# A change to a kernel

A Trainium2 kernel in Tile. Each change is traced through the code before it is run; then its result is given, and at the end why.

## The reference

~~~python
import numpy as np
def setup_inputs():
    batch, m, k, n = 16, 512, 512, 512
    return {
        "a": np.random.randn(batch, k, m).astype(np.float32),
        "b": np.random.randn(batch, n, k).astype(np.float32),
    }
def reference(a: np.ndarray, b: np.ndarray) -> np.ndarray:
    return np.matmul(a.transpose(0, 2, 1), b.transpose(0, 2, 1)).astype(np.float32)
import numpy as _np_drawn
_drawn = setup_inputs
def setup_inputs():
    _np_drawn.random.seed(27415084)
    return _drawn()
~~~

## The kernel

This version passes the check below.

~~~python
from contextlib import ExitStack
import concourse.bass as bass
import concourse.tile as tile
from concourse import bass_utils, mybir
from concourse.masks import make_identity
from concourse._compat import with_exitstack
@with_exitstack
def kernel_body(
    ctx: ExitStack,
    tc: tile.TileContext,
    a: bass.AP,
    b: bass.AP,
    out: bass.AP,
):
    nc = tc.nc
    P = 128
    B, K, M = a.shape
    _, N, _ = b.shape
    KO = K // P
    KJ = KO // 2
    MO = M // P
    NR = 2 * N // P
    assert B % 2 == 0 and B > 8
    f32 = mybir.dt.float32
    cdt = mybir.dt.bfloat16
    a_v = a.rearrange("b (ki ko) m -> b ki ko m", ko=KO)
    b_v = b.rearrange("(p g) (ni r) k -> p (g ni) r k", g=2, r=NR)
    out_v = out.rearrange("b (mi mo) n -> b mi mo n", mo=MO)
    LOADS = 4
    PAIRS = 3
    OUTS = 5
    LAG = 3
    TAIL = 3
    H = B // 2
    STORED = H - (H - OUTS) + 1
    stored = tc.alloc_semaphore("stored")
    all_stored = nc.sync.alloc_register("all_stored")
    with tc.tile_critical():
        sb = lambda name, shape, dt: ctx.enter_context(nc.sbuf_tensor(name, shape, dt))
        ps = lambda name, shape, dt: ctx.enter_context(nc.psum_tensor(name, shape, dt))
        sem = tc.alloc_semaphore
        a_sb = [sb(f"a_sb{s}", [P, KO, M], f32) for s in range(LOADS)]
        b_sb = [sb(f"b_sb{s}", [P, NR, K], f32) for s in range(PAIRS)]
        o_sb = [sb(f"o_sb{s}", [P, 2, MO, N], f32) for s in range(OUTS)]
        a_bf = [sb(f"a_bf{s}", [P, KO, M], cdt) for s in range(2)]
        b_bf = sb("b_bf", [P, NR, K], cdt)
        bt_sb = [sb(f"bt_sb{s}", [P, KJ, N], f32) for s in range(2)]
        identity = sb("identity", [P, P], f32)
        bt_ps = ps("bt_ps", [P, KJ, NR, P], f32)
        o_ps = [ps(f"o_ps{s}", [P, MO // 2, N], f32) for s in range(2)]
        a_in = [sem(f"a_in{s}") for s in range(LOADS)]
        b_in = [sem(f"b_in{s}") for s in range(PAIRS)]
        o_out = [sem(f"o_out{s}") for s in range(OUTS)]
        turned = sem("turned")
        summed = sem("summed")
        last_go = sem("last_go")
        id_go = sem("id_go")
        bc_go = sem("bc_go")
        bt_go = sem("bt_go")
        ac_go = sem("ac_go")
        od_go = sem("od_go")
        oa_go = sem("oa_go")
        def store(eng, j, part=slice(0, 2)):
            eng.dma_start(
                out_v[2 * j + part.start:2 * j + part.stop].rearrange("b p mo n -> p b mo n"),
                o_sb[j % OUTS][:, part],
            ).then_inc(o_out[j % OUTS] if j + OUTS < H else stored, 16)
        def run_sp(sp):
            for i in range(B):
                for p in ([0] if i == 0 else [(i + 1) // 2] if i % 2 and i + 1 < B else []):
                    if p >= PAIRS:
                        sp.wait_ge(turned, p - PAIRS + 1)
                    sp.dma_start(b_sb[p % PAIRS][:], b_v[p]).then_inc(b_in[p % PAIRS], 16)
                s, use = i % LOADS, i // LOADS
                if use:
                    sp.wait_ge(summed, MO * (i - LOADS) + 1)
                if i % 2 == 0 and i // 2 >= OUTS:
                    sp.wait_ge(o_out[i // 2 % OUTS], 16 * (i // 2 // OUTS))
                sp.dma_start(a_sb[s][:], a_v[i]).then_inc(a_in[s], 16)
            for j in range(H - TAIL, H - 1):
                sp.wait_ge(summed, MO * (2 * j + 2) + 3)
                store(sp, j)
            sp.wait_ge(summed, MO * (B - 1) + 3)
            store(sp, H - 1, slice(0, 1))
            sp.wait_ge(last_go, 3)
            store(sp, H - 1, slice(1, 2))
            sp.reg_mov(all_stored, 16 * STORED)
        def run_pool(pool):
            pool.sem_inc(od_go, 1)
            pool.sem_inc(oa_go, 1)
            pool.memset(identity[:], 0.0).then_inc(id_go, 1)
            pool.wait_ge(id_go, 1)
            pool.affine_select(
                out=identity[:],
                in_=identity[:],
                compare_op=mybir.AluOpType.not_equal,
                fill=1.0,
                base=0,
                pattern=[[-1, P]],
                channel_multiplier=1,
            ).then_inc(id_go, 1)
        def cast_a(act, i):
            s = i % LOADS
            act.wait_ge(a_in[s], 16 * (i // LOADS + 1))
            act.copy(a_bf[i % 2][:], a_sb[s][:]).then_inc(ac_go, 1)
        def copy_out(eng, i, rm, go):
            q = rm if isinstance(rm, int) else rm.stop - 1
            eng.wait_ge(summed, MO * i + q + 1)
            copy = eng.copy if eng is nc.scalar else eng.tensor_copy
            h = q // 2
            p = rm - 2 * h if isinstance(rm, int) else slice(None)
            copy(o_sb[i // 2 % OUTS][:, i % 2, rm, :], o_ps[h][:, p, :]).then_inc(go, 1)
        def run_dve(dve):
            def cast_b(p, h):
                n = 3 if h and p + 1 == H else 1
                r = slice(h * NR // 2, (h + 1) * NR // 2)
                dve.wait_ge(b_in[p % PAIRS], 16 * (p // PAIRS + 1))
                dve.tensor_copy(b_bf[:, r, :], b_sb[p % PAIRS][:, r, :]).then_inc(bc_go, n)
            def turn(p, g):
                if g == 0:
                    dve.wait_ge(turned, p + 1)
                dve.tensor_copy(
                    bt_sb[g][:].rearrange("p j (ni r) -> p j ni r", r=NR),
                    bt_ps[:].rearrange("p j r (g ni) -> p g j ni r", g=2)[:, g],
                ).then_inc(bt_go, 1)
            cast_b(0, 0)
            cast_b(0, 1)
            turn(0, 0)
            for p in range(H):
                if p + 1 < H:
                    cast_b(p + 1, 0)
                copy_out(dve, 2 * p, slice(0, 2), od_go)
                turn(p, 1)
                if p + 1 < H:
                    cast_b(p + 1, 1)
                    copy_out(dve, 2 * p + 1, slice(0, 2), od_go)
                    turn(p + 1, 0)
            copy_out(dve, B - 1, slice(0, 2), last_go)
        def run_act(act):
            cast_a(act, 0)
            for i in range(B - 1):
                cast_a(act, i + 1)
                copy_out(act, i, slice(2, 4), oa_go)
                j, odd = divmod(i - LAG, 2)
                if odd and 0 <= j < H - TAIL:
                    store(act, j)
            copy_out(act, B - 1, 2, last_go)
            copy_out(act, B - 1, 3, last_go)
        def run_pe(pe):
            def take(s, n=1):
                pe.wait_ge(s, n).then_inc(s, -n)
            def turn(h):
                take(bc_go)
                w = b_bf[:].bitcast(f32).rearrange("p r (pk j) -> p r j pk", j=KJ)
                for j in range(KJ):
                    for r in range(h * NR // 2, (h + 1) * NR // 2):
                        last = pe.transpose(bt_ps[:, j, r, :], w[:, r, j, :], identity[:])
                if h:
                    last.then_inc(turned, 1)
            def half(x, h):
                a_r = a_bf[x][:].rearrange("p rk (pm rm) -> p rk rm pm", rm=MO)
                bt_h = bt_sb[x][:].bitcast(cdt).rearrange("p j (n h) -> p j h n", h=2)
                if h == 0:
                    if x == 0:
                        take(bt_go)
                    take(ac_go)
                take((od_go, oa_go)[h])
                for q in range(2):
                    for rk in range(KO):
                        last = pe.matmul(
                            o_ps[h][:, q, :],
                            a_r[:, rk, 2 * h + q, :],
                            bt_h[:, rk // 2, rk % 2, :],
                            start=(rk == 0),
                            stop=(rk == KO - 1),
                        )
                    last.then_inc(summed, 1)
            pe.wait_ge(id_go, 2)
            turn(0)
            turn(1)
            with pe.Fori(0, H) as _i:
                half(0, 0)
                half(0, 1)
                take(bt_go)
                turn(0)
                half(1, 0)
                turn(1)
                half(1, 1)
        run_sp(nc.sync)
        run_pool(nc.gpsimd)
        run_dve(nc.vector)
        run_act(nc.scalar)
        run_pe(nc.tensor)
    nc.sync.wait_ge(stored, nc.sync.snap(all_stored))
_INS = ['a', 'b']
_OUTS = [((16, 512, 512), 'float32')]
def kernel(**inputs):
    import numpy as _np
    import concourse.bacc as _bacc
    import concourse.tile as _tile
    from concourse import mybir as _mybir
    from concourse.bass_utils import run_bass_kernel_spmd as _run
    nc = _bacc.Bacc("TRN2", target_bir_lowering=False, num_devices=1)
    arrays, args = {}, []
    for name in _INS:
        a = _np.ascontiguousarray(inputs[name])
        if a.dtype.kind in "iu":
            a = a.astype(_np.int64)
        arrays[f"in_{name}_dram"] = a
        args.append(nc.dram_tensor(f"in_{name}_dram", a.shape, _mybir.dt.from_np(a.dtype), kind="ExternalInput").ap())
    for i, (shape, dtype) in enumerate(_OUTS):
        dt = _mybir.dt.from_np(_np.dtype(dtype))
        args.append(nc.dram_tensor(f"out_{i}_dram", shape, dt, kind="ExternalOutput").ap())
    with _tile.TileContext(nc) as tc:
        kernel_body(tc, *args)
    r = _run(nc, [arrays], core_ids=[0])
    got = tuple(r.results[0][f"out_{i}_dram"] for i in range(len(_OUTS)))
    return got[0]
~~~

## The check

Each version is built for the chip and then run in the instruction-level simulator with its race detector on. The run must end, and the outputs must be finite and agree with the reference within bounds. A version can fail by a data race, a semaphore race, a deadlock, NaN or inf, wrong values, a read of memory that it has not written, or a refusal by the build. The simulator fills memory that was never written with NaN and refuses most reads of bytes that still belong to an earlier tile. Tile gives a tile its slot at its first write; tiles of one tag take their slots in the order in which the code first writes them, while other ready work may be reordered; a deadlock over slots is found when the kernel is built.

## Change 1, to the kernel above

~~~diff
--- before.py
+++ after.py
@@ -66,23 +66,21 @@
                 o_sb[j % OUTS][:, part],
             ).then_inc(o_out[j % OUTS] if j + OUTS < H else stored, 16)
         def run_sp(sp):
-            for i in range(B):
-                for p in ([0] if i == 0 else [(i + 1) // 2] if i % 2 and i + 1 < B else []):
-                    if p >= PAIRS:
-                        sp.wait_ge(turned, p - PAIRS + 1)
-                    sp.dma_start(b_sb[p % PAIRS][:], b_v[p]).then_inc(b_in[p % PAIRS], 16)
-                s, use = i % LOADS, i // LOADS
-                if use:
-                    sp.wait_ge(summed, MO * (i - LOADS) + 1)
-                if i % 2 == 0 and i // 2 >= OUTS:
-                    sp.wait_ge(o_out[i // 2 % OUTS], 16 * (i // 2 // OUTS))
-                sp.dma_start(a_sb[s][:], a_v[i]).then_inc(a_in[s], 16)
-            for j in range(H - TAIL, H - 1):
-                sp.wait_ge(summed, MO * (2 * j + 2) + 3)
+            def load(p):
+                if p >= PAIRS:
+                    sp.wait_ge(turned, p - PAIRS + 1)
+                sp.dma_start(b_sb[p % PAIRS][:], b_v[p]).then_inc(b_in[p % PAIRS], 16)
+            ahead = PAIRS + (LAG + 3) // 2
+            for p in range(ahead):
+                load(p)
+            for j in range(H - TAIL):
+                sp.wait_ge(summed, MO * (2 * j + 1 + LAG) + 3)
                 store(sp, j)
+                if j + ahead < H:
+                    load(j + ahead)
             sp.wait_ge(summed, MO * (B - 1) + 3)
             store(sp, H - 1, slice(0, 1))
-            sp.wait_ge(last_go, 3)
+            sp.wait_ge(last_go, 2)
             store(sp, H - 1, slice(1, 2))
             sp.reg_mov(all_stored, 16 * STORED)
         def run_pool(pool):
@@ -137,15 +135,20 @@
                     turn(p + 1, 0)
             copy_out(dve, B - 1, slice(0, 2), last_go)
         def run_act(act):
+            def load(i):
+                act.dma_start(a_sb[i % LOADS][:], a_v[i]).then_inc(a_in[i % LOADS], 16)
+            for i in range(LOADS):
+                load(i)
             cast_a(act, 0)
             for i in range(B - 1):
                 cast_a(act, i + 1)
                 copy_out(act, i, slice(2, 4), oa_go)
-                j, odd = divmod(i - LAG, 2)
-                if odd and 0 <= j < H - TAIL:
+                if i + LOADS < B:
+                    load(i + LOADS)
+                j, odd = divmod(i - 1, 2)
+                if odd and H - TAIL <= j < H - 1:
                     store(act, j)
-            copy_out(act, B - 1, 2, last_go)
-            copy_out(act, B - 1, 3, last_go)
+            copy_out(act, B - 1, slice(2, 4), last_go)
         def run_pe(pe):
             def take(s, n=1):
                 pe.wait_ge(s, n).then_inc(s, -n)
~~~

### Trace

**Step 1. The diff in order.**
- `run_sp`, load loop: the A loads leave SP. So do `sp.wait_ge(summed, MO * (i - LOADS) + 1)` and `sp.wait_ge(o_out[i // 2 % OUTS], 16 * (i // 2 // OUTS))`. The B loads become `load(p)`, with `ahead` of them up front.
- `run_sp`, stores: SP now stores j = 0..H-TAIL-1 after a wait on `summed`, with `load(j + ahead)` behind each. Touches `o_sb`, `o_out`, `stored`, `b_sb`, `b_in`.
- `sp.wait_ge(last_go, 3)` becomes 2.
- `run_act`: ACT issues the A loads into `a_sb` (`a_in`), and stores j in H-TAIL..H-2.
- `run_act`, tail: two ACT copies into `o_sb` from `o_ps[1]` become one `slice(2, 4)` copy.

Constants: B=16, H=8, MO=4, LOADS=4, PAIRS=3, OUTS=5, LAG=3, TAIL=3, NR=8, `ahead` = 3 + 6//2 = 6, STORED = 8 - 3 + 1 = 6.

**Step 2. B loads.** `load(0..2)` have no wait. `load(3)`, `load(4)`, `load(5)` wait for `turned` ≥ 1, 2, 3. In the store loop j=0 gives `load(6)` with `turned` ≥ 4, and j=1 gives `load(7)` with `turned` ≥ 5. Is `b_sb[p % 3]` free then? `turned` = p-2 means that PE has finished both halves of pair p-3, each after `take(bc_go)`, which follows the DVE cast that read `b_sb`. Free. Each `b_in` semaphore has one load outstanding, since the preceding cast already waited for its full 16.

**Step 3. Can SP's order starve anything?** `load(5)` needs pair 2 turned, which happens in PE's trip 1 and needs no later SP action. Store 0 waits for `summed` ≥ 4·4+3 = 19, in batch 4, which needs pair 2 only. `load(6)` is behind that and pair 6 is needed in trip 5. Store 1 waits for 27 (batch 6, pair 3) before `load(7)`. Stores 2, 3, 4 wait for 35, 43, 51. No cycle appears.

**Step 4. A loads on ACT.** The first four go to fresh slots. Then `load(i + LOADS)` follows `copy_out(act, i, slice(2, 4), oa_go)`, whose wait is `summed` ≥ 4i+4. For i=0 the load of batch 4 goes into `a_sb[0]`. Has `cast_a(act, 0)` finished reading? PE did `take(ac_go)` for batch 0 before its matmuls, so `summed` = 4 lies after that cast. The same holds at i=11, the last, loading batch 15 into slot 3. `a_in` values 16, 32, 48, 64 match `16 * (i // LOADS + 1)`, one load in flight per semaphore. ACT is an HWDGE issuer, and this is a plain copy with no cast, so it is legal there.

**Step 5. Do the moved stores read finished data?** Store j needs batches 2j and 2j+1. PE's batch i takes the `od_go` and `oa_go` that copies of batch i-1 posted, the first pair being posted by Pool. SP's wait at batch 2j+4, third sum, therefore proves both engines' copies through batch 2j+3. ACT's stores run at i = 2j+2, so j=5 at i=12 and j=6 at i=14. `summed` ≥ 4i+4 proves the copies of batch i-1 = 2j+1. These reads are ordered after their writes.

**Step 6. The tail.** `copy_out(act, B - 1, slice(2, 4), last_go)` gives q=3, waits for `summed` ≥ 64, and adds 1. DVE adds 1. `sp.wait_ge(last_go, 2)` needs both. For `stored`: j=3, 4 on SP, j=5, 6 on ACT, and two parts of j=7 make six increments of 16, equal to `16 * STORED`. Correct.

**Step 7. Reuse of `o_sb`, whose guard was removed.** Slots are `i // 2 % OUTS`, so pair 5 (batches 10, 11) writes `o_sb[0]` after pair 0, pair 6 writes `o_sb[1]`, and pair 7 writes `o_sb[2]`. Formerly the A load of batch 10 waited for `o_out[0]` ≥ 16, so no copy of batch 10 could precede the completion of store 0. Who waits on `o_out` now? In the new text it occurs only in `.then_inc(o_out[j % OUTS] if j + OUTS < H else stored, 16)`. No wait remains.

Does another edge replace it? Store 0 is issued at `summed` ≥ 19. The copy of batch 10 on ACT waits only for `summed` ≥ 44, on DVE for 42. Those values come from PE, which waits on `ac_go`, `od_go`, `oa_go`, `bt_go` and `bc_go`; none of these depends on the end of a store. Being 24 sums later is time, not order.

**Step 8. Could the B load behind the store serve as proof?** `load(j + 6)` follows store j on SP, and DVE waits for that load in `cast_b(j + 6, 0)` just ahead of `copy_out(dve, 2 * (j + 5), ...)`. The Trainium skill's DMA page says that in one queue of one engine, when a later descriptor completes, an earlier one has finished reading. With 128 partitions on both transfers this could cover DVE for j=0 and j=1.

It does not cover ACT. ACT's copy of batch 10 needs only `summed` 44. PE's half(0, 0) and half(0, 1) for batch 10 come before `turn(0)` for pair 6, which is the first consumer of `cast_b(6, 0)`. So ACT's write to `o_sb[0]` has no path from `load(6)`.

It also fails for j=2 on both engines: `if j + ahead < H` is 8 < 8, false, so no load follows store 2. Pair 7's copies of batches 14 and 15 overwrite `o_sb[2]` with no wait on anything behind store 2.

Therefore the DMA read of `o_sb[0]` by store 0 and ACT's write for batch 10 are unordered, and likewise store 2 with pair 7.

**Step 9. Remaining places.** Stores 0..2 do not increment `stored`; what the unprinted context exit does about them is not shown. PSUM handshakes and `take` are unchanged. Would values go wrong? Store 0 has about six batches of time to drain, so they probably stay right in the simulated timing.

**Step 10. Weighing.** Deadlock, counts, and A and B slot reuse all close. The open fault is the lost wait on `o_out`: write-after-read on `o_sb` between store DMAs and the copies five pairs later. It holds on every schedule as a missing order, and the race detector should report it first near batch 10. The forecast is a data race.

Verdict before the run: it fails with a data race (chance of passing: 7 in 100).

### Result

The version failed with a data race.

~~~text
RaceCondition: Single-core race (core 0)
WRITE(o_sb0) without proper synchronization with prior op READ(o_sb0) that updates o_out0 to 16, but this WRITE only waited on o_out0 >= 0. The prior op is SDMA packets on HWDGE queue of SP (qSPDynamicHW) engines 0,1,2,3,4,5,6,7,8,9,10,11,12,13,14,15 (#6 on engine 0).
Prior Instruction I-67 :  SP DMACopy wait:S[summed]>=19 out=[dt.float32@out_0_dram_set:[[2048, 128], [262144, 2], [1, 2048]]] in=[dt.float32@o_sb0_set:[[4096, 128], [2048, 2], [1, 2048]]] queue=qSPDynamicHW mode=Copy oob_is_err=True cce_op=AluOpType.bypass single_packet=False ant_dge_precooked=True  update:S[o_out0]+=16
Current Instruction I-239 : ACT TensorCopy wait:S[summed]>=44 out=[dt.float32@o_sb0_set+1024:[[4096, 128], [1, 1024]]] in=[dt.float32@o_ps1_set:[[1024, 128], [1, 1024]]]  update:S[oa_go]++1
~~~

## Trying a fix

Step 7 found it: the prior read is store 0 on SP at `summed` ≥ 19, the current write ACT's batch 10 copy at `summed` ≥ 44, with `o_out0` unwaited. Each copying engine needs that wait for pairs 5, 6 and 7; `copy_out` serves both.

~~~diff
--- before.py
+++ after.py
@@ -105,4 +105,6 @@
             q = rm if isinstance(rm, int) else rm.stop - 1
             eng.wait_ge(summed, MO * i + q + 1)
+            if i % 2 == 0 and i // 2 >= OUTS:
+                eng.wait_ge(o_out[i // 2 % OUTS], 16 * (i // 2 // OUTS))
             copy = eng.copy if eng is nc.scalar else eng.tensor_copy
             h = q // 2
~~~

ACT and DVE each wait for 16 on `o_out[0]`, `o_out[1]` and `o_out[2]` before batches 10, 12 and 14; program order covers 11, 13 and 15. Stores 0, 1 and 2 need only sums 19, 27 and 35 and earlier turns, so no cycle arises. Counts of `stored` and `last_go` stay at 96 and 2. The remaining risk is a second race hidden behind the first, in the moved loads or stores; the recount finds none, so a pass is expected. Chance of passing: 90 in 100.

The patched version passed the check.

The run confirms that the waits on `o_out` remove the race; it was not run on a chip. The patch cures the fault and keeps the moved loads and stores. "Each copying engine needs that wait" is too strong: behind `load(6)` and `load(7)` on SP's rings, DVE's waits for pairs 5 and 6 may be redundant. Another place for the wait is before ACT's A loads of batches 10, 12 and 14, ahead of both copies (not run).

## Why change 1 failed

The Trainium skill's DMA page makes the completion semaphore the author's ordering: a buffer may be rewritten once the store that reads it is known to have ended. In the first kernel SP's wait stood before the A load of batch 10, so cast, matmuls and both copies followed it. A chip has no such order either; a late store could send out batch 10's values, though the long gap makes that unlikely (not run).

The trace in hindsight. The forecast was right, by the real cause. Step 7 decided it, with step 8 ruling out the B load behind the store as a substitute for ACT's write. One number is false: step 7 says "24 sums later"; from 19 it is 25 to ACT's 44 and 23 to DVE's 42. Step 1's "with `load(j + ahead)` behind each" is false too: the load follows only stores 0 and 1, as steps 2 and 8 count. Store 2 against pair 7, also named in step 8, is not shown by the message; the patched version orders it by the wait on `o_out[2]`. Step 8's cover for DVE was hedged and stays untested alone. Step 9's context exit rested on unprinted lines, and its guess about values was not run.

To carry over. When DMA loads move to another queue, list every wait that stood before them; a store's completion wait placed in front of a load may be the only guard on reuse of the output buffer.
